# A change to a kernel

A Trainium2 kernel in raw Bass. Each change is traced through the code before it is run; then its result is given, and at the end why.

## The inputs

From the reference program:

~~~python
D_MODEL = 1024
BATCH = 1
SEQ = 512
DEPTH = 2
HEAD_DIM = 64
N_HEADS_SB = 4
N_HEADS_FOX = 4
DIL_PATTERNS = ((128, 1), (512, 4), (2048, 16))
N_HEADS_PER_DIL = 4
N_HEADS_DIL = N_HEADS_PER_DIL * len(DIL_PATTERNS)
N_HEADS_MEM = 4
N_MEM = 256
N_BRANCH = 4
Q_BLOCK = 128
ROPE_THETA = 10000.0
EPS = 1e-6
NEG_BIG = -1e4
W_SB = N_HEADS_SB * HEAD_DIM
W_FOX = N_HEADS_FOX * HEAD_DIM
W_DILQKV = N_HEADS_DIL * HEAD_DIM
W_DIL = N_HEADS_PER_DIL * HEAD_DIM
W_MEM = N_HEADS_MEM * HEAD_DIM
IN_SPLITS = (W_SB,) * 4 + (W_FOX,) * 4 + (N_HEADS_FOX,) + (W_DILQKV,) * 3 + (W_DIL, W_MEM, W_MEM, N_BRANCH * D_MODEL)
D_IN = 4 * W_SB + 4 * W_FOX + N_HEADS_FOX + 3 * W_DILQKV + W_DIL + 2 * W_MEM + N_BRANCH * D_MODEL
kernel_name = 'hybrid_sb_fox_dilated_mem_gated'
F32 = jnp.float32
_drawn_inputs = setup_inputs
def setup_inputs(seed: int = 0) -> dict:
    key = jax.random.key(seed)
    ks = jax.random.split(key, 13)
    def nrm(k, shape, fan_in):
        return jax.random.normal(k, shape, F32) * fan_in ** -0.5
    return {
        'x': jax.random.normal(ks[0], (BATCH, SEQ, D_MODEL), F32),
        'mem': jax.random.normal(ks[1], (BATCH, N_MEM, D_MODEL), F32),
        'ln_gain': 1.0 + 0.02 * jax.random.normal(ks[2], (DEPTH, D_MODEL), F32),
        'mem_ln_gain': 1.0 + 0.02 * jax.random.normal(ks[3], (DEPTH, D_MODEL), F32),
        'qk_gain': 1.0 + 0.02 * jax.random.normal(ks[4], (DEPTH, 6, HEAD_DIM), F32),
        'w_in': nrm(ks[5], (DEPTH, D_MODEL, D_IN), D_MODEL),
        'b_forget': jax.random.uniform(ks[6], (DEPTH, N_HEADS_FOX), F32, 2.0, 6.0),
        'w_mem_kv': nrm(ks[7], (DEPTH, D_MODEL, 2 * W_MEM), D_MODEL),
        'w_br_sb': nrm(ks[8], (DEPTH, W_SB, D_MODEL), W_SB),
        'w_br_fox': nrm(ks[9], (DEPTH, W_FOX, D_MODEL), W_FOX),
        'w_br_dil': nrm(ks[10], (DEPTH, W_DIL, D_MODEL), W_DIL),
        'w_br_mem': nrm(ks[11], (DEPTH, W_MEM, D_MODEL), W_MEM),
        'w_out': nrm(ks[12], (DEPTH, D_MODEL, D_MODEL), D_MODEL),
    }
def setup_inputs(seed=0):
    import zlib
    import numpy as np
    out = dict(_drawn_inputs(seed))
    spreads = {}
    factors = {'ln_gain': 5.208, 'mem_ln_gain': 8.0, 'qk_gain': 8.0}
    for name, (base, spread) in spreads.items():
        noise = np.random.default_rng([zlib.crc32(name.encode()), seed]).standard_normal(out[name].shape)
        drawn = base * np.exp(spread * noise) if base else spread * noise
        out[name] = __import__('jax').numpy.asarray(drawn.astype(out[name].dtype))
    for name, factor in factors.items():
        out[name] = (out[name] * factor).astype(out[name].dtype)
    return out
~~~

## The kernel

This version passes the check below. Parts that the changes do not touch are left out, as marked.

~~~python
from contextlib import ExitStack
import concourse.bass as bass
import numpy as np
from concourse import mybir
P = 128
D = 1024
S = 512
MEM = 256
DEPTH = 2
KT = D // P
HALF = KT // 2
TT = S // P
HD = 64
NH = 4
NG = 3
STRIDE = 4
ROPE_THETA = 10000.0
EPS = 1e-6
NEG = -1e30
EXP_CAP = 1e19
RAW_SLOTS = 4
SPLIT_SLOTS = 4
EARLY = SPLIT_SLOTS - 1
P_SLOTS = 3
ROOM_AT_END = 12
ROOM = 5
CONST_LOADS = 3 + 2 * DEPTH
F32 = mybir.dt.float32
F32R = mybir.dt.float32r
ALU = mybir.AluOpType
ACT = mybir.ActivationFunctionType
AX = mybir.AxisListType
DIL, SB, MM, FOX = "dil", "sb", "mem", "fox"
BRANCHES = (DIL, SB, MM, FOX)
W = NH * HD
COLS = {
# ... lines 37 to 42 left out
D_IN = GATE0 + 4 * D
GATE_ORDER = {SB: 0, FOX: 1, DIL: 2, MM: 3}
GAIN = {(FOX, "q"): 0, (FOX, "k"): 1, (DIL, "q"): 2, (DIL, "k"): 3, (MM, "q"): 4, (MM, "k"): 5}
OUT_BANK = {DIL: (0, 1, 2, 0), MM: (0, 1, 2, 0), FOX: (1, 2, 0, 1)}
N_ATT = {DIL: (4, 4), MM: (2, 2), FOX: (3, 4)}
class Tile:
    def __init__(self, kind, branch, idx):
        self.kind, self.branch, self.idx = kind, branch, idx
        self.items = []
        self.n = 0
        self.width = MEM if kind in ("mk", "mv") else S
    @property
    def normed(self):
        return self.kind == "mk" or (self.kind in "qk" and self.branch != SB)
    @property
    def rope(self):
        return self.kind in "qk" and self.branch == DIL
    @property
    def raw(self):
        return self.kind not in ("g", "y", "o")
    @property
    def of_h(self):
        return self.kind not in ("mk", "mv", "y", "o")
def plan_layer():
    steps, tiles, stream = [], [], []
    def add(kind, *args):
        steps.append((kind, *args))
    def source(t):
        if t.kind in ("mk", "mv"):
            return [("kv", h, (t.idx + 2 * (t.kind == "mv")) * P) for h in range(2)]
        if t.kind == "g":
            return [("in", h, GATE0 + GATE_ORDER[t.branch] * D + t.idx * P) for h in range(2)]
        if t.kind == "y":
            return [(t.branch, 0, t.idx * P)]
        if t.kind == "o":
            return [("out", h, t.idx * P) for h in range(2)]
        return [("in", h, COLS[t.branch][t.kind] + t.idx * P) for h in range(2)]
    def source_tiles(item):
        return 2 if stream[item][0] in BRANCHES else HALF
    def new(kind, branch=None, idx=0):
        t = Tile(kind, branch, idx)
        t.n = len(tiles)
        for s in source(t):
            t.items.append(len(stream))
            stream.append(s)
        tiles.append(t)
        return t
    def scores(b):
        if b == SB:
            order = [(p, j) for p in range(2) for j in reversed(range(TT))]
            for s in range(len(order) + 2):
                for kind, lag in (("sb_z", 0), ("sb_soft", 0), ("sb_pv", 2), ("sb_sum", 1), ("sb_plus", 0)):
                    if 0 <= s - lag < len(order):
                        for e in range(2):
                            yield (kind, *order[s - lag], e)
                        if kind == "sb_pv" and order[s - lag][1] == 0:
                            yield ("pair", b, order[s - lag][0])
            return
        rows, cols = N_ATT[b]
        def by_pair(n):
            return [(2 * p + e, c) for p in range(2) for c in range(n) for e in range(2)]
        for h, c in by_pair(rows):
            yield ("row", b, h, c)
        yield from [("room",)] * ROOM
        yield ("max", b)
        yield from [("room",)] * ROOM
        order = by_pair(cols)
        later = []
        for s in range(len(order) + 2):
            if s < len(order):
                yield ("col", b, *order[s])
            for _ in range(min(2, len(later))):
                yield later.pop(0)
            if s >= 2:
                yield ("pv", b, *order[s - 2])
                h, c = order[s - 2]
                if c == cols - 1:
                    yield ("fin", b, h)
                    later += [("inv", b, h), ("fin2", b, h)]
                    if h % 2:
                        later.append(("pair", b, h // 2))
        yield from later
    waiting = {2: [], 3: [], 4: [], 5: []}
    def dense(group, others=(), lag=1):
        others = list(others)
        places = sum(source_tiles(n) for t in group for n in t.items)
        done = given = 0
        order = [(t, h, i) for t in group for h, item in enumerate(t.items) for i in range(source_tiles(item))]
        for t, h, i in order:
            item = t.items[h]
            if i == 0:
                add("split", item + SPLIT_SLOTS - 1)
            add("mm", t, h, i)
            done += 1
            while given * places < len(others) * done:
                steps.append(others[given])
                given += 1
            if i < source_tiles(item) - 1:
                continue
            if h == 0:
                if waiting[2] and waiting[2][-1].rope:
                    add("low", waiting[2][-1])
                for r in waiting[5]:
                    add("post5", r)
                waiting[5] = []
                while len(waiting[2]) >= lag and not (waiting[3] and waiting[3][-1].rope and waiting[2][0].rope):
                    waiting[3].append(waiting[2].pop(0))
                    add("post2", waiting[3][-1])
            if h == len(t.items) - 1:
                add("post1", t)
                for r in waiting[3]:
                    add("post3", r)
                for r in waiting[4]:
                    add("post4", r)
                waiting[5] = waiting[4]
                waiting[4] = [r for r in waiting[3] if r.rope]
                waiting[3] = []
                waiting[2].append(t)
    def pair_of(kind, b):
        return [new(kind, b, i) for i in range(2)]
    dense([new(kind, DIL, i) for kind in "qk" for i in range(6)], [("room",), ("x_sum",)] + [("room",)] * 6
          + [("mem_square",), ("mem_scale",)] + [("mem_t", c) for c in range(4)] + [("room",)] * 2, lag=2)
    dense([new(*t) for v, t in enumerate((("mk", MM, 0), ("mk", MM, 1), ("mv", MM, 0), ("mv", MM, 1)))
           for t in (("v", DIL, v), t)] + [new("v", DIL, i) for i in (4, 5)] + pair_of("z", DIL), lag=2)
    dense(pair_of("z", SB) + pair_of("q", SB) + pair_of("k", SB) + pair_of("v", SB)
          + pair_of("z", MM) + [new("f", FOX)] + pair_of("q", MM) + pair_of("k", FOX),
          [*scores(DIL), *scores(SB)] + [("room",)] * ROOM_AT_END)
    dense(pair_of("q", FOX) + pair_of("v", FOX) + pair_of("z", FOX) + [new("g", DIL, dt) for dt in range(KT)],
          [*scores(MM), *scores(FOX)])
    for dt in range(KT):
        dense([new("g", SB, dt)] + ([new("y", FOX, dt - 1)] if dt else []))
        dense([new("g", MM, dt), new("y", DIL, dt), new("y", SB, dt)])
# ... lines 175 to 180 left out
    add("out", 2)
    assert all(t.kind == "o" for t in waiting[2]) and not any(waiting[i] for i in (3, 4, 5))
    return steps, tiles, stream
class Signal:
    now = 0
    def __init__(self, sem, keys):
        self.sem = sem
        self.n = {k: i + 1 for i, k in enumerate(keys)}
        assert len(self.n) == len(keys)
    def of(self, key, ago=0):
        return self.sem, self.n[key] + (Signal.now - ago) * len(self.n)
    def before(self, key):
        n = self.of(key)[1] - 1
        return (self.sem, n) if n else None
class Ring:
    def __init__(self, n, users):
        self.n, self.users = n, users
        self.at = {u[0]: i for i, u in enumerate(users)}
    def slot(self, user):
        return (self.at[user] + Signal.now * len(self.users)) % self.n
    def before(self, user):
        i = self.at[user] - self.n
        if i >= 0:
            return self.users[i][1].of(self.users[i][2])
        return self.users[i][1].of(self.users[i][2], ago=1) if Signal.now else None
# ... lines 206 to 222 left out
    rope = np.stack([np.concatenate([cos, cos] * 2), np.concatenate([-sin, sin] * 2)], 1)
    return dict(square=square, pick=pick, rope=rope.astype(np.float32))
IDENT, ONES, HEADSUM, LATER, EARLIER, M_CAUSAL, M_STRICT, M_BAND, M_COMB_T, M_COMB = range(10)
def build(nc, x_in, mem_in_dram, ln_gain, mem_ln_gain, qk_gain, w_in, b_forget, w_mem_kv, w_br, w_out,
          c_square, c_pick, c_rope, out):
    steps, tiles, stream = plan_layer()
    n_items = len(stream)
    all_items = DEPTH * n_items
    of_kind = lambda kind: [s[1:] for s in steps if s[0] == kind]
    x_dram = nc.dram_tensor("x_scratch", (P, KT * S), F32, kind="Internal").ap()
    ctx = ExitStack()
    with ctx:
        def sb(name, shape, dt=F32):
            return ctx.enter_context(nc.sbuf_tensor(name, shape, dt))
        def bank(name):
            return ctx.enter_context(nc.psum_tensor(name, [P, 512], F32))
        def sem(name):
            return ctx.enter_context(nc.semaphore(name))
        h_hi = sb("h_hi", [P, KT, S], F32R)
        h_lo = sb("h_lo", [P, KT, S], F32R)
        w_raw = sb("w_raw", [P, RAW_SLOTS, HALF * P])
        w_hi = sb("w_hi", [P, SPLIT_SLOTS, HALF * P], F32R)
# ... lines 245 to 257 left out
        normed = sb("normed", [P, S])
        turned = sb("turned", [P, S])
        x_rstd_row = sb("x_rstd_row", [P, S])
        inv_den = sb("inv_den", [P, S])
        o_norm = sb("o_norm", [P, S])
        rope = sb("rope", [P, 2, S])
# ... lines 264 to 309 left out
        T = bank("turn")
        R = [bank("score0"), bank("score1")]
# ... lines 312 to 330 left out
        w_hi_ready, w_lo_ready, w_used = sem("w_hi_ready"), sem("w_lo_ready"), sem("w_used")
        def signal(name, keys):
            return Signal(sem(name), list(keys))
        def posts(i, test):
            return [s[1].n for s in steps if s[0] == f"post{i}" and test(s[1])]
        def last_y(t):
            return (t.kind, t.branch, t.idx) == ("y", FOX, KT - 1)
        def plain(t):
            return t.branch == SB and t.kind in ("q", "k")
        tile_at = {(t.kind, t.branch, t.idx): t.n for t in tiles}
        normed_tiles = [t.n for t in tiles if t.normed]
# ... lines 342 to 349 left out
        mem_turned = signal("mem_turned", range(4))
        mem_full = signal("mem_full", range(4))
        mem_hi_ready = signal("mem_hi_ready", range(4))
        mem_lo_ready = signal("mem_lo_ready", range(4))
        ones_set = signal("ones_set", [0])
        raw_ready = signal("raw_ready", posts(1, lambda t: t.raw))
        f_raw = signal("f_raw", [0])
        g_kept = signal("g_kept", posts(1, lambda t: t.kind == "g"))
        sig_exp = signal("sig_exp", posts(1, lambda t: t.kind in ("z", "g")))
        sig_capped = signal("sig_capped", gates)
        sig_ln = signal("sig_ln", gates)
        sig_ready = signal("sig_ready", gates)
        z_ready = signal("z_ready", posts(3, lambda t: t.kind == "z"))
# ... lines 363 to 397 left out
        max_kept = signal("max_kept", [DIL])
        max_ready = signal("max_ready", [b for (b,) in of_kind("max")])
# ... lines 400 to 418 left out
        sum_done = signal("sum_done", sbk)
        log_a = signal("log_a", sbk)
        a_ready = signal("a_ready", sbk)
        sb_pv_done = signal("sb_pv_done", sbk)
        def bank_taken(t):
            if t.raw:
                return (f_raw, 0) if t.kind == "f" else (raw_ready, t.n)
            return {"g": (g_kept, t.n), "y": (y_gated, t.n), "o": (x_new, t.idx)}[t.kind]
        def raw_through(t):
            if t.kind == "z":
                return z_ready, t.n
            if t.kind == "f":
                return f_sum, "softplus"
            if t.n in v_turned.n:
                return v_turned, t.n
            return (normed_ready, t.n) if t.normed else (qk_lo_ready, t.n)
# ... lines 435 to 441 left out
        normed_users, turned_users = [[], []], [[], []]
        for s in steps:
# ... lines 444 to 446 left out
                if s[1].rope:
                    turned_users[i].append((s[1].n, qk_lo_ready, s[1].n))
            elif s[0] == "post2" and s[1].kind == "f":
                normed_users[0].append((s[1].n, f_sum, "scan"))
                turned_users[0].append((s[1].n, f_turned, 0))
            elif s == ("max", DIL):
                turned_users[0].append(("max", max_ready, DIL))
            elif s[0] == "x_sum":
                turned_users[0].append(("x_sum", x_total, 0))
        normed_ring, turned_ring = [Ring(1, u) for u in normed_users], [Ring(1, u) for u in turned_users]
        gated_ring = Ring(2, [(n, y_added, n) for n in y_added.n] + [(tile_at["y", FOX, KT - 1], last_m, "sum")])
        def in_out_bank(s):
            return s[0] == "row" and s[1] == DIL and s[3] % 2 == 1
# ... lines 460 to 463 left out
        for s in steps:
            if s[0] == "x_sum":
                turn_users.append(("x_sum", x_rstd, "ln"))
            elif s[0] == "post2" and s[1].normed:
                (out_users[2] if s[1].n in in_other_bank else turn_users).append((s[1].n, rstd_ln, s[1].n))
            elif s[0] == "post2" and s[1].n in v_turned.n:
                (out_users[2] if s[1].n in in_other_bank else turn_users).append((s[1].n, v_ready, s[1].n))
            elif s[0] == "post3" and s[1].kind == "f":
                turn_users.append((s[1].n, f_col_ready, 0))
            elif s == ("max", DIL):
                turn_users += [(("max", DIL, 0), max_kept, DIL), (("max", DIL, 1), max_ready, DIL)]
            elif s[0] == "max":
                turn_users.append((("max", s[1], 0), max_ready, s[1]))
            elif s[0] == "mem_t":
# ... lines 478 to 498 left out
        def wait(eng, what):
            if what:
                eng.wait_ge(*what)
        def rows_of(h):
            return slice(h % 2 * HD, h % 2 * HD + HD)
        def den_rows(h):
            return rows_of(h + 1)
        def flat(ap):
            return ap.rearrange("p a s -> p (a s)")
        def item_width(g):
            return (2 if stream[g % n_items][0] in BRANCHES else HALF) * P
        def global_item(n):
            return Signal.now * n_items + n
        def turn_place(t):
            return A1 if t.n in in_other_bank else T
        def score_bank(s):
            return (O, A0)[s[2] % 2] if in_out_bank(s) else R[score_ring.slot(s)]
        def score_free(s):
            return (out_ring[s[2] % 2] if in_out_bank(s) else score_ring).before(s)
        def turn_place_free(t):
            return (out_ring[2] if t.n in in_other_bank else turn_ring).before(t.n)
        def rope_place(t):
            return rope_tiles.index(t.n) % 2 if t.rope else 0
        def normed_place(t):
            return normed_of[rope_place(t)]
        def square_parts(t):
            return [part[:, square_ring.slot(t.n), :] for part in (og_dil_hi, og_dil_lo)]
        def cosine_place(t):
            return probs[:, 1 + rope_place(t), :]
        def turned_place(t):
            return turned_of[rope_place(t)]
        def halves_there(t):
            i = rope_tiles.index(t.n)
            return halves_in[i % 2], 64 * (Signal.now * len(rope_tiles) // 2 + i // 2 + 1)
        def token_stage(i):
            return (flat(raw[:, :, :]), flat(sig[:, :, :]), mem_tok[:, 0, :], mem_tok[:, 1, :])[i]
        def x_square_place(kt):
            return sig[:, kt % 2, :] if kt else turned[:, :]
        def turn_bank(i, a):
            return (R[a], (O, A0)[a])[i % 2]
        def sb_width(j):
            return S - j * P
        def sig_place(t):
            return sig_dil[:, t.idx, :] if (t.kind, t.branch) == ("g", DIL) else sig[:, sig_ring.slot(t.n), :]
        def qk_place(t):
            if t.kind == "mk":
                return mk_hi[:, t.idx, :], mk_lo[:, t.idx, :]
            hi, lo = (q_of if t.kind == "q" else k_of)[t.branch]
            i = t.idx + (k_first[t.branch] if t.kind == "k" else 0)
            return hi[:, i, :], lo[:, i, :]
        @block.sync
        def _(sp):
            def load_item(g):
                layer, n = divmod(g, n_items)
                name, half, col = stream[n]
                if name in BRANCHES:
                    src = w_br[name][layer, :, :, col:col + P]
                    dst = w_raw[:, g % RAW_SLOTS, 0:2 * P].rearrange("p (k c) -> p k c", k=2)
                else:
                    full = {"in": w_in, "kv": w_mem_kv, "out": w_out}[name]
                    src = full[layer, :, half * HALF:(half + 1) * HALF, col:col + P]
                    dst = w_raw[:, g % RAW_SLOTS, :].rearrange("p (k c) -> p k c", k=HALF)
                sp.dma_start(dst, src).then_inc(w_in_sem[g % RAW_SLOTS], 16)
# ... lines 562 to 630 left out
        def _(pe):
            def mm(o, lhsT, rhs, start=False, stop=False):
                return nc.tensor.matmul(o, lhsT, rhs, start=start, stop=stop, skip_group_check=True)
            def three(o, wh, wl, xh, xl, start, stop):
                mm(o, wh, xh, start=start)
                mm(o, wh, xl)
                return mm(o, wl, xh, stop=stop)
            def three_twice(both, start):
                for part in range(3):
                    for o, wh, wl, xh, xl in both:
                        mm(o, wl if part == 2 else wh, xl if part == 1 else xh, start=start and part == 0)
            def out_bank(i):
                return (R[0], R[1], O, A0)[i]
# ... lines 644 to 654 left out
            def once(what):
                sem_, n = what
                if seen.get(sem_.num, 0) < n:
                    seen[sem_.num] = n
                    pe.wait_ge(sem_, n)
            for l in range(DEPTH):
                Signal.now = l
                def operand(t, kt):
                    if t.kind in ("mk", "mv"):
                        once(mem_lo_ready.of(kt // 2))
                        c = slice(kt % HALF * MEM, (kt % HALF + 1) * MEM)
                        return mem_hi[kt // HALF][:, c], mem_lo[kt // HALF][:, c]
                    if t.kind == "y":
                        once(og_lo_ready.of((t.branch, kt)))
                        return og[t.branch][0][kt], og[t.branch][1][kt]
                    if t.kind == "o":
                        once(last_m.of("lo") if kt == KT - 1 else m_lo_ready.of(kt))
                        return m_hi[kt], m_lo[kt]
                    if l:
                        once(h_lo_ready.of(kt, ago=1))
                    else:
                        once((first_h_lo[0], kt + 1))
                        once((first_h_lo[1], kt + 1))
                    return h_hi[:, kt, :], h_lo[:, kt, :]
                def qk_there(kind, branch, idx):
                    once(qk_lo_ready.of(tile_at[kind, branch, idx]))
                for s in steps:
# ... lines 682 to 716 left out
                    elif kind == "mm":
# ... lines 718 to 722 left out
                            wait(pe, dense_ring.before(t.n))
                        if i == 0:
                            pe.wait_ge(w_lo_ready, g + 1)
                        xh, xl = operand(t, half * HALF + i)
                        wh = w_hi[:, g % SPLIT_SLOTS, i * P:(i + 1) * P]
                        wl = w_lo[:, g % SPLIT_SLOTS, i * P:(i + 1) * P]
                        last = three(o, wh, wl, xh, xl, half == 0 and i == 0, half == len(t.items) - 1 and i == parts - 1)
                        if i == parts - 1:
                            last.then_inc(w_used, 1)
                    elif kind == "post2" and s[1].normed:
                        t = s[1]
                        once((setup, 5))
                        wait(pe, turn_place_free(t))
# ... lines 736 to 745 left out
                    elif kind == "post2" and s[1].n in v_turned.n:
                        t = s[1]
                        once((setup, 5))
                        wait(pe, turn_place_free(t))
                        pe.wait_ge(*raw_ready.of(t.n))
                        src = raw[:, raw_ring.slot(t.n), :]
                        for i in range(t.width // P):
                            strided = t.branch == DIL and t.idx >= 2
                            part = src[:, i:S:STRIDE] if strided else src[:, i * P:(i + 1) * P]
                            last = nc.tensor.transpose(turn_place(t)[:, i * P:(i + 1) * P], part, ident)
                        last.then_inc(v_turned.sem, 1)
                    elif kind == "post3" and s[1].kind == "f":
                        wait(pe, turn_ring.before(s[1].n))
                        pe.wait_ge(*f_sum.of("scan"))
                        for i in range(TT):
                            last = nc.tensor.transpose(T[:, i * NH:(i + 1) * NH],
                                                       turned[0:NH, i * P:(i + 1) * P], rconst[0:NH, IDENT, 0:NH].bitcast(F32))
                        last.then_inc(f_turned.sem, 1)
# ... lines 764 to 775 left out
                        def masked(bank_, at, blocks, n):
                            o = bank_[:, at:at + n * P].rearrange("p (a b c) -> p a b c", a=n // 2, c=P)
                            return mm(o, rc(IDENT), blocks[:, None, :, :].to_broadcast((P, n // 2, 2, P)), stop=True)
# ... lines 779 to 851 left out
                        def products(at, width, tile, keys, queries):
                            key_tile = tile + k_first[b]
                            three_twice([(o_[:, at:at + width], kh[r_, key_tile, keys], kl[r_, key_tile, keys],
                                          qh[r_, tile, queries], ql[r_, tile, queries]) for h_, r_, o_ in both], at == 0)
                        def less_maximum(h_, o, row, stop=False):
                            return mm(o, pick[:, h_:h_ + 1].to_broadcast((P, P)), row, stop=stop)
                        def masked(o, blocks):
                            return mm(o, rc(IDENT), blocks, stop=True)
# ... lines 860 to 898 left out
                        def values(v, i, tile):
                            once(v_ready.of(tile))
                            return (v[:, i, pair, 0:2, :] if h % 2 == 0 else v[:, i, pair, 1:3, :])\
                                .rearrange("p s c -> p (s c)")
# ... lines 903 to 962 left out
            def first_split(j):
                act.wait_ge(w_in_sem[j], 16)
                act.activation(w_hi[:, j, :], w_raw[:, j, :], ACT.Copy).then_inc(w_hi_ready, 1)
            def first_square(i):
                act.wait_ge(x_tok_in[i], 16)
                if i:
                    act.wait_ge(first_squares, i)
                act.activation(flat(square[:, :, :]), token_stage(i), ACT.Square, accum_out=first_ms[:, i:i + 1])\
                    .then_inc(first_squares, 1)
            def first_high(u):
                act.wait_ge(x_placed, 4 * u + 4)
                c = slice(u * MEM, (u + 1) * MEM)
                for kt in range(KT):
                    act.activation(h_hi[:, kt, c], xT[:, kt, c], ACT.Copy, scale=ln_all[:, kt:kt + 1]).then_inc(first_h_hi, 1)
# ... lines 977 to 990 left out
                def log_exp(t):
                    act.wait_ge(*sig_capped.of(t.n))
                    act.activation(sig_place(t), sig_place(t), ACT.Ln).then_inc(sig_ln.sem, 1)
                    act.wait_ge(*sig_ln.of(t.n))
                    act.activation(sig_place(t), sig_place(t), ACT.Exp, scale=-1.0).then_inc(sig_ready.sem, 1)
# ... lines 996 to 1177 left out
        def _(dve):
            dve.memset(eps, EPS).then_inc(setup, 1)
            dve.memset(one, 1.0).then_inc(setup, 1)
            def x_place(i):
                for a in range(2):
                    dve.wait_ge(x_turned, 2 * i + a + 1)
                    dve.tensor_copy(xT[:, 4 * a:4 * a + 4, i * P:(i + 1) * P],
                                    turn_bank(i, a)[:, :].rearrange("p (k s) -> p k s", k=4)).then_inc(x_placed, 1)
            def first_low(u, kt):
                c = slice(u * MEM, (u + 1) * MEM)
                dve.wait_ge(first_h_hi, u * KT + kt + 1)
                dve.scalar_tensor_tensor(out=h_lo[:, kt, c], in0=xT[:, kt, c], scalar=ln_all[:, kt:kt + 1],
                                         in1=f(h_hi[:, kt, c]), op0=ALU.mult, op1=ALU.subtract).then_inc(first_h_lo[u], 1)
            x_place(0)
            x_place(1)
# ... lines 1193 to 1203 left out
            def h_low(kt, layer):
                dve.wait_ge(*h_hi_ready.of(kt))
                dve.scalar_tensor_tensor(out=h_lo[:, kt, :], in0=xT[:, kt, :],
                                         scalar=ln_all[:, layer * KT + kt:layer * KT + kt + 1],
                                         in1=f(h_hi[:, kt, :]), op0=ALU.mult, op1=ALU.subtract).then_inc(h_lo_ready.sem, 1)
            def add_squares(kt):
                dve.wait_ge(*x_squares.of(kt))
                if kt >= 2:
                    dve.wait_ge(*x_summed.of(kt - 1))
                dve.tensor_tensor(turned[:, :], turned[:, :], x_square_place(kt), ALU.add).then_inc(x_summed.sem, 1)
            def constants_in_place():
                dve.wait_ge(const_in, 16 * CONST_LOADS)
                dve.wait_ge(setup_pool, 5)
                stage = flat(probs[:, :, :])
                for l in range(DEPTH):
                    last = dve.tensor_scalar(qk_g[:, 6 * l:6 * l + 6:2], qk_g[:, 6 * l:6 * l + 6:2], HD ** -0.5, None, ALU.mult)
                last.then_inc(setup, 1)
                dve.tensor_copy(rconst[:, :, :].rearrange("p a b -> p (a b)"), stage[:, 0:9 * P]).then_inc(setup, 1)
                dve.tensor_copy(pick[0:NH, :], stage[0:NH, 9 * P:9 * P + NH]).then_inc(setup, 1)
                dve.wait_ge(setup, 5)
            for l in range(DEPTH):
                Signal.now = l
                def cap(t):
                    dve.wait_ge(*sig_exp.of(t.n))
                    dve.tensor_scalar(sig_place(t), sig_place(t), EXP_CAP, 1.0, ALU.min, ALU.add)\
                        .then_inc(sig_capped.sem, 1)
                for s in steps:
# ... lines 1231 to 1253 left out
                    elif kind == "post1":
# ... lines 1255 to 1258 left out
                        elif t.kind == "g":
                            if t.branch != DIL:
                                wait(dve, sig_ring.before(t.n))
                            elif t.idx == 0:
                                dve.wait_ge(*plus_lo.of(sbk[-1]))
                                dve.wait_ge(*a_ready.of(sbk[-1]))
                        dve.wait_ge(w_used, global_item(t.items[-1]) + 1)
                        if t.of_h:
                            dve.wait_ge(*x_rstd.of("exp"))
                        if t.kind == "f":
                            v = raw[0:NH, raw_ring.slot(t.n), :]
                            dve.tensor_tensor(v, bank_[0:NH, :], x_rstd_row[0:NH, :], ALU.mult).then_inc(f_raw.sem, 1)
                            dve.wait_ge(*f_raw.of(0))
                            dve.tensor_scalar(v, v, bias_f, None, ALU.add).then_inc(raw_ready.sem, 1)
                        elif t.kind == "g":
                            dve.tensor_tensor(sig_place(t), bank_[:, :], x_rstd_row[:, :], ALU.mult).then_inc(g_kept.sem, 1)
                        elif t.of_h:
                            dve.tensor_tensor(raw[:, raw_ring.slot(t.n), :], bank_[:, :], x_rstd_row[:, :], ALU.mult)\
                                .then_inc(raw_ready.sem, 1)
                        elif t.raw:
                            dve.tensor_copy(raw[:, raw_ring.slot(t.n), 0:t.width], bank_[:, 0:t.width])\
                                .then_inc(raw_ready.sem, 1)
                        elif t.kind == "y" and t.branch == DIL:
                            dve.wait_ge(*sig_ready.of(tile_at["g", DIL, t.idx]))
                            if t.idx >= 2:
                                dve.wait_ge(*m_lo_ready.of(t.idx - 2))
# ... lines 1285 to 1289 left out
                        elif t.kind == "y":
# ... lines 1291 to 1295 left out
                            if last_y(t):
                                a = acc[t.idx % 2][:, :]
                                dve.wait_ge(*y_gated.of(t.n))
                                dve.wait_ge(*y_added.of(tile_at["y", MM, t.idx]))
                                dve.tensor_tensor(a, a, gated[gated_ring.slot(t.n)], ALU.add).then_inc(last_m.sem, 1)
                        else:
                            if t.idx == 0:
# ... lines 1303 to 1311 left out
                    elif kind == "post2" and s[1].kind in ("z", "g"):
                        cap(s[1])
                    elif kind == "post2" and s[1].normed:
                        t = s[1]
                        g = GAIN[(MM, "k") if t.kind == "mk" else (t.branch, t.kind)]
                        wait(dve, normed_ring[rope_place(t)].before(t.n))
                        if (l, t.n) == (0, normed_tiles[0]):
                            constants_in_place()
                        dve.wait_ge(*rstd_ready.of(t.n))
                        dve.scalar_tensor_tensor(out=normed_place(t)[:, 0:t.width], in0=raw[:, raw_ring.slot(t.n), 0:t.width],
                                                 scalar=qk_g[:, 6 * l + g:6 * l + g + 1],
                                                 in1=square[:, square_ring.slot(t.n), 0:t.width],
                                                 op0=ALU.mult, op1=ALU.mult).then_inc(normed_ready.sem, 1)
                    elif kind == "low":
                        t = s[1]
                        hi, lo = square_parts(t)
                        dve.wait_ge(*square_hi_ready.of(t.n))
                        dve.tensor_tensor(lo, square[:, square_ring.slot(t.n), :], f(hi), ALU.subtract)\
                            .then_inc(square_lo_ready.sem, 1)
                    elif kind == "post4":
                        t = s[1]
                        swapped = turned_place(t)
                        dve.wait_ge(*halves_there(t))
                        dve.tensor_tensor(swapped, swapped, rope[:, 1, :], ALU.mult).then_inc(sin_done.sem, 1)
                        dve.wait_ge(*sin_done.of(t.n))
                        dve.wait_ge(*cos_done.of(t.n))
                        dve.tensor_tensor(swapped, cosine_place(t), swapped, ALU.add).then_inc(rope_done.sem, 1)
                    elif kind in ("post3", "post5") and s[1].normed and s[1].rope == (kind == "post5"):
                        t = s[1]
                        hi, lo = qk_place(t)
                        src = turned_place(t) if t.rope else normed[:, :]
                        dve.wait_ge(*qk_hi_ready.of(t.n))
                        dve.tensor_tensor(lo, src[:, 0:t.width], f(hi), ALU.subtract).then_inc(qk_lo_ready.sem, 1)
                    elif kind == "post2" and plain(s[1]):
                        t = s[1]
                        hi, lo = qk_place(t)
                        dve.wait_ge(*qk_hi_ready.of(t.n))
                        dve.scalar_tensor_tensor(out=lo, in0=raw[:, raw_ring.slot(t.n), :],
                                                 scalar=HD ** -0.5 if t.kind == "q" else 1.0, in1=f(hi),
                                                 op0=ALU.mult, op1=ALU.subtract).then_inc(qk_lo_ready.sem, 1)
                    elif kind == "post2" and last_y(s[1]):
                        i = s[1].idx
                        dve.wait_ge(*m_hi_ready.of(i))
                        dve.tensor_tensor(m_lo[i], acc[i % 2][:, :], f(m_hi[i]), ALU.subtract).then_inc(last_m.sem, 1)
                    elif kind == "post2" and s[1].kind == "f":
                        v = raw[0:NH, raw_ring.slot(s[1].n), :]
                        dve.wait_ge(*raw_ready.of(s[1].n))
                        wait(dve, normed_ring[0].before(s[1].n))
                        wait(dve, turned_ring[0].before(s[1].n))
                        dve.tensor_scalar(normed[0:NH, :], v, -1.0, 0.0, ALU.mult, ALU.max).then_inc(f_sum.sem, 1)
                        dve.wait_ge(*f_act.of("ln"))
                        dve.wait_ge(*f_sum.of("relu"))
                        dve.tensor_tensor(normed[0:NH, :], normed[0:NH, :], square[0:NH, square_ring.slot(s[1].n), :], ALU.add).then_inc(f_sum.sem, 1)
                        dve.wait_ge(*f_sum.of("softplus"))
                        dve.tensor_tensor_scan(turned[0:NH, :], normed[0:NH, :], normed[0:NH, :], 0.0, ALU.add, ALU.max)\
                            .then_inc(f_sum.sem, 1)
                    elif kind == "post3" and s[1].kind == "f":
                        dve.wait_ge(*f_turned.of(0))
                        dve.tensor_copy(forget_col[:, :, :].rearrange("p a b -> p (a b)"), T[:, 0:TT * NH])\
                            .then_inc(f_col_ready.sem, 1)
                    elif kind == "row":
                        b, h, c = key = s[1:]
                        dve.wait_ge(*row_done.of(key))
                        src = score_bank(s)
                        def negated(out_, in_):
                            return dve.tensor_reduce(out=out_, in_=in_, axis=AX.X, op=ALU.max, negate=True)
# ... lines 1378 to 1391 left out
                    elif kind == "max":
# ... lines 1393 to 1395 left out
                            before = next(k for k in reversed(of_kind("col")) if k[0] == last_max[last_max.index(b) - 1])
                            dve.wait_ge(*col_done.of(before, ago=int(b == last_max[0])))
                        dve.wait_ge(*max_turned.of((b, 0)))
                        if b != DIL:
                            dve.tensor_copy(negmax_r[0:NH, :], T[0:NH, :]).then_inc(max_ready.sem, 1)
                        else:
                            wait(dve, turned_ring[0].before("max"))
                            dve.tensor_copy(turned[0:NH, :], T[0:NH, :]).then_inc(max_kept.sem, 1)
                            dve.wait_ge(*max_kept.of(DIL))
                            dve.wait_ge(*max_turned.of((b, 1)))
                            natural = lambda ap: ap.rearrange("p (u r) -> p r u", r=STRIDE)
                            dve.tensor_tensor(natural(negmax_r[0:NH, :]), T[0:NH, :].rearrange("p (r u) -> p r u", r=STRIDE),
                                              natural(turned[0:NH, :]), ALU.min).then_inc(max_ready.sem, 1)
                    elif kind == "col" and s[1] == DIL:
                        b, h, c = key = s[1:]
                        bank_, to = (ap.rearrange("p (a b) -> p a b", b=P)
                                     for ap in (R[score_ring.slot(s)][:, :], probs[:, probs_ring.slot(key), :]))
                        banded = f(rconst[:, M_CAUSAL - 1:M_BAND:M_BAND - M_CAUSAL, :])
                        causal, comb = f(rc(M_CAUSAL)), f(rc(M_COMB))
                        def masked(blocks, mask):
                            return dve.tensor_tensor(to[:, blocks, :], bank_[:, blocks, :], mask, ALU.add)
# ... lines 1417 to 1433 left out
                    elif kind == "pair":
                        b, p = key = s[1:]
                        z = silu_z[:, BRANCHES.index(b) % 2, p, :]
                        dve.wait_ge(*z_ready.of(tile_at["z", b, p]))
                        if b == SB:
                            wait(dve, og_lo_ready.before(key))
                            dve.wait_ge(*sb_pv_done.of((p, 0, 1)))
                            dve.tensor_tensor(o_norm[:, :], O[:, :], z, ALU.mult).then_inc(pair_gated.sem, 1)
                        else:
                            dve.wait_ge(*o_ready.of((b, 2 * p + 1)))
# ... lines 1444 to 1471 left out
        @block.gpsimd
        def _(pool):
            pool.memset(vt[:, :, :, 1, :], 1.0).then_inc(setup_pool, 1)
            pool.memset(vm[:, :, :, 1, :], 1.0).then_inc(setup_pool, 1)
            for padded in (pick[:, :], forget_r[:, :], negmax_r[:, :]):
                pool.memset(f(padded), 0.0).then_inc(setup_pool, 1)
            def low(g):
                pool.wait_ge(w_hi_ready, g + 1)
                c = slice(0, item_width(g))
                pool.tensor_tensor(w_lo[:, g % SPLIT_SLOTS, c], w_raw[:, g % RAW_SLOTS, c],
                                   f(w_hi[:, g % SPLIT_SLOTS, c]), ALU.subtract).then_inc(w_lo_ready, 1)
            for g in range(EARLY):
                low(g)
            for l in range(DEPTH):
                Signal.now = l
                for s in steps:
                    kind = s[0]
                    if kind == "split":
# ... lines 1490 to 1492 left out
                        if g >= SPLIT_SLOTS:
                            pool.wait_ge(w_used, g - SPLIT_SLOTS + 1)
                        low(g)
                    elif kind == "mem_t":
                        c = s[1]
                        part = slice(c % 2 * S, (c % 2 + 1) * S)
                        pool.wait_ge(*mem_hi_ready.of(c))
                        pool.tensor_tensor(mem_lo[c // 2][:, part], probs[:, mem_ring.slot(c), :],
                                           f(mem_hi[c // 2][:, part]), ALU.subtract).then_inc(mem_lo_ready.sem, 1)
                    elif kind == "post1" and (s[1].kind, s[1].branch, s[1].idx) == ("v", DIL, 0):
                        pool.wait_ge(x_saved, 16 * KT * (l + 1))
                        if l:
                            pool.wait_ge(*h_lo_ready.of(KT - 1, ago=1))
                            pool.wait_ge(*x_squares.of(KT - 1, ago=1))
                        pool.memset(v_dil[:, :].rearrange("p (a s c) -> p a s c", s=3, c=HD)[:, :, 1, :], 1.0)\
                            .then_inc(ones_set.sem, 1)
                    elif kind == "post3" and s[1].kind == "z":
                        t = s[1]
                        pool.wait_ge(*mem_turned.of(3))
                        b = BRANCHES.index(t.branch)
                        if b >= 2:
# ... lines 1514 to 1548 left out
def kernel(x, mem, ln_gain, mem_ln_gain, qk_gain, w_in, b_forget, w_mem_kv,
# ... lines 1550 to 1552 left out
    def features_down(g):
        return np.asarray(g).reshape(DEPTH, KT, P).transpose(0, 2, 1)
# ... lines 1555 to 1566 left out
    ap = {k[3:]: nc.dram_tensor(k, v.shape, mybir.dt.from_np(v.dtype), kind="ExternalInput").ap()
          for k, v in arrays.items()}
    result = nc.dram_tensor("result", (S, D), F32, kind="ExternalOutput").ap()
    def rows_split(w):
        return w.rearrange("l (k p) c -> l p k c", p=P)
# ... lines 1572 to 1579 left out
~~~

## The check

Each version is built for the chip and then run in the instruction-level simulator with its race detector on. The run must end, and the outputs must be finite and agree with the reference within bounds. A version can fail by a data race, a semaphore race, a deadlock, NaN or inf, wrong values, a read of memory that it has not written, or a refusal by the build. The simulator fills memory that was never written with NaN and refuses most reads of bytes that still belong to an earlier tile. The race detector takes semaphore waits and drains, with what follows from them, as order. Queue order serves between TensorE's matmuls and transposes, except in the row-tile case below; on another engine it does not order a compute instruction's write after an earlier compute instruction's read, whatever the distance. It also counts as data races, when nothing orders them, two engines on one PSUM bank and 32-partition quadrant, reads included; two matmuls from different row tiles of one tiling mode into one bank and quadrant; and two Pool instructions in which different Q7 cores both read or both write the same 16 partitions, the cores being counted from each operand's start partition. A wait on an engine's compute instruction covers its earlier compute instructions. Most reads of SBUF or PSUM bytes last written under another tensor's name are refused, padding included.

## Change 1, to the kernel above

~~~diff
--- before.py
+++ after.py
@@ -18,6 +18,7 @@
 EPS = 1e-6
 NEG = -1e30
 EXP_CAP = 1e19
+F_LOW = 32
 RAW_SLOTS = 4
 SPLIT_SLOTS = 4
 EARLY = SPLIT_SLOTS - 1
@@ -155,7 +156,7 @@
                 for r in waiting[4]:
                     add("post4", r)
                 waiting[5] = waiting[4]
-                waiting[4] = [r for r in waiting[3] if r.rope]
+                waiting[4] = [r for r in waiting[3] if r.rope or r.kind == "f"]
                 waiting[3] = []
                 waiting[2].append(t)
     def pair_of(kind, b):
@@ -164,8 +165,8 @@
           + [("mem_square",), ("mem_scale",)] + [("mem_t", c) for c in range(4)] + [("room",)] * 2, lag=2)
     dense([new(*t) for v, t in enumerate((("mk", MM, 0), ("mk", MM, 1), ("mv", MM, 0), ("mv", MM, 1)))
            for t in (("v", DIL, v), t)] + [new("v", DIL, i) for i in (4, 5)] + pair_of("z", DIL), lag=2)
-    dense(pair_of("z", SB) + pair_of("q", SB) + pair_of("k", SB) + pair_of("v", SB)
-          + pair_of("z", MM) + [new("f", FOX)] + pair_of("q", MM) + pair_of("k", FOX),
+    dense([new("f", FOX)] + pair_of("z", SB) + pair_of("q", SB) + pair_of("k", SB) + pair_of("v", SB)
+          + pair_of("z", MM) + pair_of("q", MM) + pair_of("k", FOX),
           [*scores(DIL), *scores(SB)] + [("room",)] * ROOM_AT_END)
     dense(pair_of("q", FOX) + pair_of("v", FOX) + pair_of("z", FOX) + [new("g", DIL, dt) for dt in range(KT)],
           [*scores(MM), *scores(FOX)])
@@ -353,7 +354,7 @@
         mem_lo_ready = signal("mem_lo_ready", range(4))
         ones_set = signal("ones_set", [0])
         raw_ready = signal("raw_ready", posts(1, lambda t: t.raw))
-        f_raw = signal("f_raw", [0])
+        f_raw = signal("f_raw", ["low", "sum", "scaled"])
         g_kept = signal("g_kept", posts(1, lambda t: t.kind == "g"))
         sig_exp = signal("sig_exp", posts(1, lambda t: t.kind in ("z", "g")))
         sig_capped = signal("sig_capped", gates)
@@ -422,7 +423,7 @@
         sb_pv_done = signal("sb_pv_done", sbk)
         def bank_taken(t):
             if t.raw:
-                return (f_raw, 0) if t.kind == "f" else (raw_ready, t.n)
+                return (f_raw, "sum") if t.kind == "f" else (raw_ready, t.n)
             return {"g": (g_kept, t.n), "y": (y_gated, t.n), "o": (x_new, t.idx)}[t.kind]
         def raw_through(t):
             if t.kind == "z":
@@ -468,7 +469,7 @@
                 (out_users[2] if s[1].n in in_other_bank else turn_users).append((s[1].n, rstd_ln, s[1].n))
             elif s[0] == "post2" and s[1].n in v_turned.n:
                 (out_users[2] if s[1].n in in_other_bank else turn_users).append((s[1].n, v_ready, s[1].n))
-            elif s[0] == "post3" and s[1].kind == "f":
+            elif s[0] == "post4" and s[1].kind == "f":
                 turn_users.append((s[1].n, f_col_ready, 0))
             elif s == ("max", DIL):
                 turn_users += [(("max", DIL, 0), max_kept, DIL), (("max", DIL, 1), max_ready, DIL)]
@@ -726,7 +727,12 @@
                         xh, xl = operand(t, half * HALF + i)
                         wh = w_hi[:, g % SPLIT_SLOTS, i * P:(i + 1) * P]
                         wl = w_lo[:, g % SPLIT_SLOTS, i * P:(i + 1) * P]
-                        last = three(o, wh, wl, xh, xl, half == 0 and i == 0, half == len(t.items) - 1 and i == parts - 1)
+                        start, stop = half == 0 and i == 0, half == len(t.items) - 1 and i == parts - 1
+                        if t.kind == "f":
+                            mm(o, wh, xh, start=start)
+                            last = mm(o, wh, xl, stop=stop)
+                        else:
+                            last = three(o, wh, wl, xh, xl, start, stop)
                         if i == parts - 1:
                             last.then_inc(w_used, 1)
                     elif kind == "post2" and s[1].normed:
@@ -754,7 +760,7 @@
                             part = src[:, i:S:STRIDE] if strided else src[:, i * P:(i + 1) * P]
                             last = nc.tensor.transpose(turn_place(t)[:, i * P:(i + 1) * P], part, ident)
                         last.then_inc(v_turned.sem, 1)
-                    elif kind == "post3" and s[1].kind == "f":
+                    elif kind == "post4" and s[1].kind == "f":
                         wait(pe, turn_ring.before(s[1].n))
                         pe.wait_ge(*f_sum.of("scan"))
                         for i in range(TT):
@@ -1221,6 +1227,7 @@
                 dve.tensor_copy(rconst[:, :, :].rearrange("p a b -> p (a b)"), stage[:, 0:9 * P]).then_inc(setup, 1)
                 dve.tensor_copy(pick[0:NH, :], stage[0:NH, 9 * P:9 * P + NH]).then_inc(setup, 1)
                 dve.wait_ge(setup, 5)
+            constants_in_place()
             for l in range(DEPTH):
                 Signal.now = l
                 def cap(t):
@@ -1267,8 +1274,12 @@
                             dve.wait_ge(*x_rstd.of("exp"))
                         if t.kind == "f":
                             v = raw[0:NH, raw_ring.slot(t.n), :]
-                            dve.tensor_tensor(v, bank_[0:NH, :], x_rstd_row[0:NH, :], ALU.mult).then_inc(f_raw.sem, 1)
-                            dve.wait_ge(*f_raw.of(0))
+                            dve.tensor_copy(v, bank_[F_LOW:F_LOW + NH, :]).then_inc(f_raw.sem, 1)
+                            dve.wait_ge(*f_raw.of("low"))
+                            dve.tensor_tensor(v, v, bank_[0:NH, :], ALU.add).then_inc(f_raw.sem, 1)
+                            dve.wait_ge(*f_raw.of("sum"))
+                            dve.tensor_tensor(v, v, x_rstd_row[0:NH, :], ALU.mult).then_inc(f_raw.sem, 1)
+                            dve.wait_ge(*f_raw.of("scaled"))
                             dve.tensor_scalar(v, v, bias_f, None, ALU.add).then_inc(raw_ready.sem, 1)
                         elif t.kind == "g":
                             dve.tensor_tensor(sig_place(t), bank_[:, :], x_rstd_row[:, :], ALU.mult).then_inc(g_kept.sem, 1)
@@ -1315,8 +1326,6 @@
                         t = s[1]
                         g = GAIN[(MM, "k") if t.kind == "mk" else (t.branch, t.kind)]
                         wait(dve, normed_ring[rope_place(t)].before(t.n))
-                        if (l, t.n) == (0, normed_tiles[0]):
-                            constants_in_place()
                         dve.wait_ge(*rstd_ready.of(t.n))
                         dve.scalar_tensor_tensor(out=normed_place(t)[:, 0:t.width], in0=raw[:, raw_ring.slot(t.n), 0:t.width],
                                                  scalar=qk_g[:, 6 * l + g:6 * l + g + 1],
@@ -1328,7 +1337,7 @@
                         dve.wait_ge(*square_hi_ready.of(t.n))
                         dve.tensor_tensor(lo, square[:, square_ring.slot(t.n), :], f(hi), ALU.subtract)\
                             .then_inc(square_lo_ready.sem, 1)
-                    elif kind == "post4":
+                    elif kind == "post4" and s[1].rope:
                         t = s[1]
                         swapped = turned_place(t)
                         dve.wait_ge(*halves_there(t))
@@ -1365,7 +1374,7 @@
                         dve.wait_ge(*f_sum.of("softplus"))
                         dve.tensor_tensor_scan(turned[0:NH, :], normed[0:NH, :], normed[0:NH, :], 0.0, ALU.add, ALU.max)\
                             .then_inc(f_sum.sem, 1)
-                    elif kind == "post3" and s[1].kind == "f":
+                    elif kind == "post4" and s[1].kind == "f":
                         dve.wait_ge(*f_turned.of(0))
                         dve.tensor_copy(forget_col[:, :, :].rearrange("p a b -> p (a b)"), T[:, 0:TT * NH])\
                             .then_inc(f_col_ready.sem, 1)
@@ -1475,8 +1484,15 @@
             pool.memset(vm[:, :, :, 1, :], 1.0).then_inc(setup_pool, 1)
             for padded in (pick[:, :], forget_r[:, :], negmax_r[:, :]):
                 pool.memset(f(padded), 0.0).then_inc(setup_pool, 1)
+            f_items = tiles[tile_at["f", FOX, 0]].items
             def low(g):
                 pool.wait_ge(w_hi_ready, g + 1)
+                if g % n_items in f_items:
+                    by_tile = lambda ap: ap.rearrange("p (k c) -> p k c", c=P)
+                    high, whole = by_tile(w_hi[:, g % SPLIT_SLOTS, :]), by_tile(w_raw[:, g % RAW_SLOTS, :])
+                    pool.tensor_tensor(high[:, :, F_LOW:F_LOW + NH], whole[:, :, 0:NH], f(high[:, :, 0:NH]), ALU.subtract)\
+                        .then_inc(w_lo_ready, 1)
+                    return
                 c = slice(0, item_width(g))
                 pool.tensor_tensor(w_lo[:, g % SPLIT_SLOTS, c], w_raw[:, g % RAW_SLOTS, c],
                                    f(w_hi[:, g % SPLIT_SLOTS, c]), ALU.subtract).then_inc(w_lo_ready, 1)
~~~

### Trace

1. The diff, hunk by hunk.
 - Constant `F_LOW = 32`.
 - `plan_layer`: `waiting[4]` also keeps the f tile, so f gets `post4` and then `post5`.
 - The f tile moves from after `pair_of("z", MM)` to the front of the third dense group.
 - `f_raw` gets three keys; `bank_taken` for f becomes `(f_raw, "sum")`.
 - The T bank's user for f is listed at `post4` instead of `post3`.
 - PE: f takes two products per k tile and no `w_lo`.
 - PE: the transposes of `turned` into T move to `post4`.
 - DVE: `constants_in_place()` moves ahead of the layer loop.
 - DVE: f's `post1` reads bank rows 32:36, then 0:4, in four instructions on `raw[0:NH]`.
 - DVE: the old `constants_in_place()` call in normed `post2` goes; rope `post4` is guarded; the forget copy moves to `post4`.
 - Pool: for f items `low` writes the remainder into `w_hi` columns 32:36 of each k tile, instead of `w_lo`.

2. Does the packed weight give the right product? `by_tile` views 4*128 columns as k=4, c=128. Columns 32:36 receive `whole[0:4] - high[0:4]`. With a 128-column stationary operand, output rows 0:4 hold hi·(xh+xl) and rows 32:36 hold lo·(xh+xl). Their sum is the projection, with a lo·lo term besides. The values are sound.

3. Who orders the new write into `w_hi`? Pool waits `w_hi_ready >= g + 1`, so the ACT write of the slot has landed. PE reads after `pe.wait_ge(w_lo_ready, g + 1)`, and Pool still increments that once per item. Its reads (columns 0:4) and its write (32:36) are disjoint. At the slot's next use Pool waits `w_used >= g - 3`. ACT's wait before rewriting the slot is left out. Both views are SBUF, legal for Pool. This closes on the printed lines.

4. f's `post1`. In layer 0 `f_raw` goes 1, 2, 3; in layer 1, 4, 5, 6. Each wait names the value just produced: "low" 1, "sum" 2, "scaled" 3. `tensor_copy` takes one PSUM input; `tensor_tensor(v, v, bank_[0:NH])` takes one SBUF and one PSUM input, so the limit of one PSUM tensor in the Trainium skill's "PSUM — Partial Sum Buffer" is kept. Rows 32:36 were written by the 128-column product. The bank is handed on at "sum", after both bank reads. `w_used` for the tile's last item is waited on before the first read. Closed.

5. The constants. `setup` goes 1, 2 from the two memsets, then 3, 4, 5, and `dve.wait_ge(setup, 5)` follows. The DMA and Pool sides are `const_in >= 112` (16*7) and `setup_pool >= 5`; Pool posts its five memsets first. The issue lines of the const loads are left out, so whether any of them needs later DVE work is not decided here.

6. Where do f's posts fall? The second dense group ends with `waiting[2] = [z DIL 0, z DIL 1]` under lag 2. The third has lag 1 and tiles of 8 `mm` places.
 - f is places 1–8. At place 4, `post2` of both z DIL tiles; at place 8, `post1 f` and `post3` for them; `waiting[2] = [f]`.
 - z SB 0 is places 9–16. At place 12, `post2 f`; at place 16, `post1 z`, `post3 f`, then `waiting[4] = [f]`.
 - z SB 1 is places 17–24. At place 24, `post1`, `post3 z SB 0`, `post4 f`.
 - At place 28 comes `post5 f`; the DVE branch needs `normed`, which f lacks.

7. Where does `("max", DIL)` fall? `scores(DIL)` yields 16 rows (index 0–15), 5 rooms (16–20), then max at index 21. Its total is 16+5+1+5+16+16+4+8+2 = 73. `scores(SB)` gives 8*5*2 + 2 = 82. With 12 rooms at the end there are 167 others. Places: 15 tiles * 8 = 120. Index 21 is emitted at the first `done` with 21*120 = 2520 < 167*done. Place 15 gives 2505, too few; place 16 gives 2672. So max comes after the `mm` of place 16 and before that place's posts. It stands between `post2 f` (place 12) and `post4 f` (place 24).

8. Does that order upset the rings? `turned_users[0]` is filled in step order: at `post2 f` it gets `(f, f_turned, 0)`, at max it gets `("max", max_ready, DIL)`. The rope tiles and `x_sum` are in the first dense group, so nothing comes between. `Ring(1, u)` makes `turned_ring[0].before("max")` equal `f_turned.of(0)`. In the old order f was the 11th tile (after places 1–80), far behind max, and waited for `max_ready` instead.
 `turn_users` lists f at `post4`, so its order is `("max", DIL, 0)`, `("max", DIL, 1)`, f. z SB 0 and z SB 1 do not use T. T is one bank; the construction line of `turn_ring` is left out, but its users all name that bank.

9. Run DVE and PE by hand in layer 0.
 - DVE, place 12: the scan writes `turned[0:NH]` and increments `f_sum`.
 - DVE, max: `wait_ge(*max_turned.of((b, 0)))`, then `wait(dve, turned_ring[0].before("max"))`, that is `f_turned >= 1`. Neither `max_kept` nor `max_ready` is posted before this.
 - PE posts `f_turned` only in `kind == "post4"` for f, place 24. Ahead of it stands `wait(pe, turn_ring.before(s[1].n))`, which resolves to `max_ready` of DIL.
 So DVE waits for `f_turned` before `max_ready`, and PE waits for `max_ready` before `f_turned`.

10. Could a left-out PE line loosen this? PE's max branch is not printed. Its second turn takes T behind `max_kept` by the user list, which would stop PE still earlier, at place 16. If it does not stop there, the printed wait at `post4` does. No other printed increment raises `f_turned`, and DVE's queue holds `max_ready` behind the blocked wait. The cycle does not depend on engine speed.

11. Would the old `post3` place have helped? `post3 f` is also at place 16 but after max, so the extra stage is not the sole cause; moving f ahead of max is.

12. The remaining places: any `post4` and `post5` branches on ACT, SP and Pool, and the keys of any signals drawn from `posts(4, ...)`, would be in the left-out lines, so the f tile's effect there stays open.

13. Weighed: the packing, the PSUM reads and `f_raw` close. The ring order of `turned` against T forms a two-engine cycle in layer 0 on every schedule, before the first layer gives a result. Nothing found on the printed lines fails sooner. The forecast is a deadlock: DVE in `("max", DIL)` on `f_turned`, PE at max or at `post4` of f.

Verdict before the run: it deadlocks (chance of passing: 4 in 100).

### Result

The version deadlocked.

~~~text
DeadlockException: Deadlock detected!
simulate(): machine quiescent with 16 timeline(s) still parked — deadlock:
  Core 0: DVE waits for PE, PE waits for DVE.
  Core 0: DVE is stuck at I-11896 (TensorCopy, kernel.py:1412): f_turned (Sem166) is 0 and must be >= 1. PE I-2154 (Matmult, kernel.py:767) would add 1, but comes 74 instructions after I-2071, where PE is stuck; 1 more instruction would add to it.
  Core 0: PE is stuck at I-2071 (Matmult, kernel.py:844): max_kept (Sem181) is 0 and must be >= 1. DVE I-11896 (TensorCopy, kernel.py:1412) would add 1, but DVE is stuck at it; 1 more instruction would add to it.
  Core 0: PL is stuck at I-14000 (TensorTensor, kernel.py:1497): w_hi_ready (Sem126) is 55 and must be >= 56
~~~

## Trying a fix

Steps 9 and 10 hold. DVE's f_turned 0 of 1 at I-11896 is `turned_ring[0].before("max")`. PE's max_kept 0 of 1 at I-2071 is the earlier stop of step 10. Placing f ahead of z SB 0 caused it, so f's `post2` must follow max.

~~~diff
--- before.py
+++ after.py
@@ -166,5 +166,5 @@
     dense([new(*t) for v, t in enumerate((("mk", MM, 0), ("mk", MM, 1), ("mv", MM, 0), ("mv", MM, 1)))
            for t in (("v", DIL, v), t)] + [new("v", DIL, i) for i in (4, 5)] + pair_of("z", DIL), lag=2)
-    dense([new("f", FOX)] + pair_of("z", SB) + pair_of("q", SB) + pair_of("k", SB) + pair_of("v", SB)
+    dense([new("z", SB, 0), new("f", FOX), new("z", SB, 1)] + pair_of("q", SB) + pair_of("k", SB) + pair_of("v", SB)
           + pair_of("z", MM) + pair_of("q", MM) + pair_of("k", FOX),
           [*scores(DIL), *scores(SB)] + [("room",)] * ROOM_AT_END)
~~~

The group keeps 120 places and 167 others, so max stays at place 16. As second tile, f has `post2` at place 20 and `post4` at 32. Both rings then list max before f, and f waits for `max_ready`, already ahead on DVE. Left-out rings and any signal keyed by every `post4` could still miscount in layer 1. The build accepted the left-out lines, which weighs moderately for a pass. Chance of passing: 76 in 100.

The patched version deadlocked.

~~~text
DeadlockException: Deadlock detected!
simulate(): machine quiescent with 30 timeline(s) still parked — deadlock:
  core 0 I-12041: parked on SemWait { wait: SyncWait { sync_type: semaphore, id: 201, ant_name: Some("sum_done"), wait_mode: sem_ge_imm, wait_value: Some(3), wait_reg: None }, receive_overhead_ns: 7 }
  core 0 I-12043: parked on DeviceAcquire { device: Engine { engine: DVE, component: WAIT_STAGE }, role: OTHER, parts: DeviceParts { mask: 65535, mode: 0 } }
  core 0 I-12045: parked on DeviceAcquire { device: Engine { engine: DVE, component: WAIT_STAGE }, role: OTHER, parts: DeviceParts { mask: 65535, mode: 0 } }
  core 0 I-14056: parked on SemWait { wait: SyncWait { sync_type: semaphore, id: 128, ant_name: Some("w_used"), wait_mode: sem_ge_imm, wait_value: Some(65), wait_reg: None }, receive_overhead_ns: 8 }
[cut]
~~~

### A second try, on top of the first

The first fault is gone: DVE is past max and now wants `sum_done` 3, the third SB key. A hidden one shows. The change's early f tile delays the SB tiles behind it by 8 places. V SB 0 fills places 57 to 64, so its transposes, in `post2`, come at place 68. The first `sb_pv` is index 91, place 66, and likely waits on PE for that tile's `v_ready`. Index 93, the third sum, is place 67. Pool's `w_used` 65 is item 64, v SB 1's first half, ending at place 68. PE's own line is cut. The SB q, k and v tiles need their old places. Z SB 1 can give way: placed ninth, it has `post3` at 80, while its pair is index 154, place 111. More rooms would instead shift every SB step.

~~~diff
--- before.py
+++ after.py
@@ -166,5 +166,5 @@
     dense([new(*t) for v, t in enumerate((("mk", MM, 0), ("mk", MM, 1), ("mv", MM, 0), ("mv", MM, 1)))
            for t in (("v", DIL, v), t)] + [new("v", DIL, i) for i in (4, 5)] + pair_of("z", DIL), lag=2)
-    dense([new("z", SB, 0), new("f", FOX), new("z", SB, 1)] + pair_of("q", SB) + pair_of("k", SB) + pair_of("v", SB)
+    dense([new("z", SB, 0), new("f", FOX)] + pair_of("q", SB) + pair_of("k", SB) + pair_of("v", SB) + [new("z", SB, 1)]
           + pair_of("z", MM) + pair_of("q", MM) + pair_of("k", FOX),
           [*scores(DIL), *scores(SB)] + [("room",)] * ROOM_AT_END)
~~~

V SB 0 returns to places 49 to 56, with `post2` at 60 and `post3` at 64, before the first `sb_pv` at 66. F keeps its place after max, and the z tiles keep their mutual order. Z MM stays 8 places later than before the change but is used in the next group. Left open are the left-out `raw` and `sig` rings, any signals keyed by f's `post4` in layer 1, and the packed values, which no run has yet compared with the reference. Chance of passing: 77 in 100.

The patched version passed the check.

The run confirms that the new order ends both deadlocks and that layer 1 and the packed values pass; it was not run on a chip. That `sb_pv` waits on `v_ready` was guessed from left-out lines, and the run only fits it. The first try's "f's `post2` must follow max" is too strong: finishing f's transposes before max, or keeping max's copy of T out of `turned`, would also break that cycle. The second try's "The SB q, k and v tiles need their old places" is too strong as well. By the counts only v SB 0 came too late: in the first try k SB 0 still had its `post2` at place 52, before the first `sb_z` at index 73, place 53. The patch gives up f's first place and lets z SB 1 and z MM come later than before the change.

## Why change 1 failed

Each in-order queue must reach a release before any wait that depends on it, directly or through other queues. The rule comes from the code and the messages. For `turned`, the passing kernel kept it by placing f eleventh: max took the buffer first, and f waited for `max_ready`, which DVE had already passed.

The second fault breaks the same rule, likely within PE's own queue: a product that needs a value tile stands ahead of that tile's transposes. The SB steps follow the count of places, not the tiles that they read, so moving a tile ahead of the value tiles shifts only one side. Before the change v SB 0 filled places 49 to 56 and was turned at place 60, before the first `sb_pv`.

The Trainium skill's "Debugging Trainium Hangs" names unsatisfiable semaphore waits as a cause of hangs, so a chip would hang too (not run).

The trace in hindsight. The verdict before the run was right. Steps 7 to 9 decided it: max at place 16, f's `post4` at place 24, and `before("max")` equal to `f_turned.of(0)`. The recount holds: 73 + 82 + 12 = 167 others, 120 places, 2505 below 2520 below 2672. Step 10 rested on a left-out PE line and named two possible stops; the message settles it as the earlier one. The trace placed f and max but not the SB value tiles against `sb_pv`, so it missed the second fault, which the first one hid. Steps 3, 5 and 12 left open the ACT slot wait, the constant loads and any hidden `post4`/`post5` branches. The patched version keeps those changes and the check raised nothing there; that settles nothing about the chip.

To carry over. When a tile moves earlier in a step plan that also derives ring users, recompute each ring's predecessor around it, and check that the releasing engine reaches that release before it waits for the step now queued behind it. Then recount the tiles pushed later against the interleaved steps that read them.
